# A change to a kernel

A Trainium2 kernel in Tile. Each change is traced through the code before it is run; then its result is given, and at the end why.

## The inputs

From the reference program:

~~~python
D_MODEL = 1024
BATCH = 1
SEQ = 1024
DEPTH = 1
MIX_WIDTH = D_MODEL
POOL_WIDTH = MIX_WIDTH // 2
POOL_WINDOWS = (2, 4, 8, 16)
N_POOL_GROUPS = len(POOL_WINDOWS)
POOL_GROUP_DIM = POOL_WIDTH // N_POOL_GROUPS
RET_WIDTH = MIX_WIDTH - POOL_WIDTH
RET_HEADS = 4
RET_HEAD_DIM = RET_WIDTH // RET_HEADS
RET_CHUNK = 128
ROPE_BASE = 10000.0
IN_WIDTH = POOL_WIDTH + 4 * RET_WIDTH
D_FF = 2816
EPS = 1e-6
kernel_name = "macaron_pool_retention_hybrid"
_drawn_inputs = setup_inputs
def setup_inputs(seed: int = 0) -> dict:
    key = jax.random.key(seed)
    ks = jax.random.split(key, 20)
    f32 = jnp.float32
    def nrm(k, shape, fan_in):
        return jax.random.normal(k, shape, f32) * (fan_in ** -0.5)
    def gain(k, shape):
        return 1.0 + 0.05 * jax.random.normal(k, shape, f32)
    L = DEPTH
    return {
        "x": jax.random.normal(ks[0], (BATCH, SEQ, D_MODEL), f32),
        "ffn1_norm": gain(ks[1], (L, D_MODEL)),
        "ffn1_w1": nrm(ks[2], (L, D_MODEL, D_FF), D_MODEL),
        "ffn1_w3": nrm(ks[3], (L, D_MODEL, D_FF), D_MODEL),
        "ffn1_w2": nrm(ks[4], (L, D_FF, D_MODEL), D_FF),
        "mix_norm": gain(ks[5], (L, D_MODEL)),
        "w_in": nrm(ks[6], (L, D_MODEL, IN_WIDTH), D_MODEL),
        "pool_w": nrm(ks[7], (L, N_POOL_GROUPS, POOL_GROUP_DIM, POOL_GROUP_DIM), POOL_GROUP_DIM),
        "pool_scale": gain(ks[8], (L, POOL_WIDTH)),
        "ret_norm": gain(ks[9], (L, RET_WIDTH)),
        "w_out": nrm(ks[10], (L, MIX_WIDTH, D_MODEL), MIX_WIDTH),
        "ffn2_norm": gain(ks[11], (L, D_MODEL)),
        "ffn2_w1": nrm(ks[12], (L, D_MODEL, D_FF), D_MODEL),
        "ffn2_w3": nrm(ks[13], (L, D_MODEL, D_FF), D_MODEL),
        "ffn2_w2": nrm(ks[14], (L, D_FF, D_MODEL), D_FF),
        "final_norm": gain(ks[15], (D_MODEL,)),
    }
def setup_inputs(seed=0):
    import zlib
    import numpy as np
    out = dict(_drawn_inputs(seed))
    spreads = {}
    factors = {'ret_norm': 3.411, 'ffn2_norm': 3.474}
    for name, (base, spread) in spreads.items():
        noise = np.random.default_rng([zlib.crc32(name.encode()), seed]).standard_normal(out[name].shape)
        drawn = base * np.exp(spread * noise) if base else spread * noise
        out[name] = __import__('jax').numpy.asarray(drawn.astype(out[name].dtype))
    for name, factor in factors.items():
        out[name] = (out[name] * factor).astype(out[name].dtype)
    return out
~~~

## The kernel

This version passes the check below.

~~~python
from contextlib import ExitStack
from itertools import chain
import concourse.bass as bass
import concourse.tile as tile
from concourse import mybir
from concourse._compat import with_exitstack
F32 = mybir.dt.float32
F32R = mybir.dt.float32r
AF = mybir.ActivationFunctionType
ALU = mybir.AluOpType
PSUM = bass.MemoryType.PSUM
DRAM = bass.MemoryType.DRAM
P = 128
T = 1024
D = 1024
FF = 2816
NK = D // P
NF = FF // P
HT = 512
EPS = 1e-6
HEADS = 4
WINDOWS = (2, 4, 8, 16)
CHUNKS = [list(range(a, b)) for a, b in ((0, 4), (4, 10), (10, 16), (16, 22))]
U = 512
PAD = 16
@with_exitstack
def block(ctx, tc, a):
    nc = tc.nc
    const = ctx.enter_context(tc.tile_pool(name="const", bufs=1))
    wp = ctx.enter_context(tc.tile_pool(name="wp", bufs=3))
    up = ctx.enter_context(tc.tile_pool(name="up", bufs=1))
    rp = ctx.enter_context(tc.tile_pool(name="rp", bufs=1))
    pp = ctx.enter_context(tc.tile_pool(name="pp", bufs=8, space=PSUM))
    dp = ctx.enter_context(tc.tile_pool(name="dp", bufs=1, space=DRAM))
    ones = const.tile([P, P], F32R, name="ones")
    raw = wp.tile([P, U], F32, name="raw", tag="raw")
    nc.vector.memset(raw[:, :P], 1.0)
    nc.scalar.copy(ones, raw[:, :P])
    cols = const.tile([P, 40], F32, name="cols")
    g_ffn1, g_mix, g_ffn2, g_fin = (cols[:, 8 * i:8 * i + 8] for i in range(4))
    g_ret, s_pool = cols[:, 32:36], cols[:, 36:40]
    invc = const.tile([P, 16], F32, name="invc")
    def ps(n=HT):
        t = pp.tile([P, HT], F32, name="ps", tag="ps")
        return t[:, :n]
    def split(src, hi, lo, lo_eng=None):
        nc.scalar.copy(hi, src)
        (lo_eng or nc.vector).tensor_tensor(out=lo, in0=src, in1=hi.bitcast(F32), op=ALU.subtract)
    early = {}
    def fetch(*key, into=None):
        if key not in early:
            raw = wp.tile([P, U], F32, name="raw", tag="raw")
            nc.sync.dma_start(out=raw, in_=a[key[0]][key[1:]])
            early[key] = into or tuple(wp.tile([P, U], F32R, name="w" + p, tag="w" + p) for p in "hl")
            split(raw, *early[key])
    def unit(*key, then=None):
        fetch(*key)
        if then:
            fetch(*then)
        return early.pop(key)
    def mm3(out, l, r, start, stop):
        (lh, ll), (rh, rl) = l, r
        nc.tensor.matmul(out, lh, rh, start=start, stop=False)
        nc.tensor.matmul(out, ll, rh, start=False, stop=False)
        nc.tensor.matmul(out, lh, rl, start=False, stop=stop)
    def cut(pair, *idx):
        return tuple(x[idx] for x in pair)
    def halves(n=2):
        return [slice(i * T // n, (i + 1) * T // n) for i in range(n)]
    HV = halves()
    class Norm:
        def __init__(self, tmp):
            self.tmp = tmp
            self.r = rp.tile([P, T], F32, name="r", tag="r")
        def add(self, x, sl, first):
            if first:
                nc.scalar.activation(self.r[:, sl], x, AF.Square)
                return
            sq = self.tmp.tile([P, HT], F32, name="sq", tag="t0", bufs=2)[:, :sl.stop - sl.start]
            nc.scalar.activation(sq, x, AF.Square)
            nc.vector.tensor_tensor(out=self.r[:, sl], in0=self.r[:, sl], in1=sq, op=ALU.add)
        def finish(self, sl, tmp=None):
            r = self.r[:, sl]
            s = (tmp or self.tmp).tile([P, HT], F32, name="rs", tag="t1", bufs=2)[:, :sl.stop - sl.start]
            for _ in rstd(r, D, r, s):
                pass
    def rstd(sq, n, r, s, eng=nc.vector):
        w = r.shape[-1]
        def t(tag, dt=F32):
            return rp.tile([P, HT], dt, name=tag, tag=tag)[:, :w]
        hi, lo = t("n0", F32R), t("n1", F32R)
        split(sq, hi, lo)
        yield
        o = ps(w)
        nc.tensor.matmul(o, ones, hi, start=True, stop=False)
        nc.tensor.matmul(o, ones, lo, start=False, stop=True)
        v = t("n2")
        nc.vector.tensor_scalar(out=v, in0=o, scalar1=1.0 / n, scalar2=EPS, op0=ALU.mult, op1=ALU.add)
        nc.scalar.activation(r, v, AF.Abs_reciprocal_sqrt)
        eng.tensor_tensor(out=s, in0=r, in1=r, op=ALU.mult)
        eng.tensor_tensor(out=s, in0=s, in1=v, op=ALU.mult)
        eng.tensor_scalar(out=s, in0=s, scalar1=-0.5, scalar2=1.5, op0=ALU.mult, op1=ALU.add)
        eng.tensor_tensor(out=r, in0=r, in1=s, op=ALU.mult)
    def u_tile(k, pool=up):
        return tuple(pool.tile([P, T], F32R, name=f"u{p}{k}", tag=f"u{p}{k}") for p in "hl")
    def scale_split(x, gain, hi, lo):
        nc.scalar.activation(hi, x, AF.Copy, scale=gain)
        nc.vector.scalar_tensor_tensor(
            out=lo, in0=x, scalar=gain, in1=hi.bitcast(F32), op0=ALU.mult, op1=ALU.subtract
        )
    def ffn(pool, x, u, r, w13, w2, norm, done, feed=None, after=None, last=False):
        keys, at, per = [], 0, U // P
        for fbs in CHUNKS:
            keys += [(w13, fb, w, kk) for fb in fbs for kk in range(2) for w in range(2)]
            keys += [(w2, at + i) for i in range(NK * len(fbs) // per)]
            at += NK * len(fbs) // per
        follow = dict(zip(keys, keys[1:] + [after]))
        def weights(*key):
            return unit(*key, then=follow[key])
        if feed:
            fetch(*keys[0])
            feed(0)
            follow[keys[0]] = None
        at = 0
        for ci, fbs in enumerate(CHUNKS):
            final = last and ci == len(CHUNKS) - 1
            g = {}
            for i, fb in enumerate(fbs):
                if last and i < 4:
                    g[fb] = u_tile(i)
                else:
                    g[fb] = tuple(pool.tile([P, T], F32R, name=f"g{p}{i}", tag=f"g{p}{i}") for p in "hl")
                acc = [[ps() for _ in HV] for _ in range(2)]
                for kk in range(2):
                    for w in range(2):
                        wu = weights(w13, fb, w, kk)
                        for k in range(4):
                            kb = 4 * kk + k
                            if feed and ci == i == w == 0 and kb < NK - 1:
                                feed(kb + 1)
                            st = cut(wu, slice(None), slice(k * P, k * P + P))
                            for h, sl in enumerate(HV):
                                mm3(acc[w][h], st, cut(u[kb], slice(None), sl), kb == 0, kb == NK - 1)
                    if norm:
                        norm.pop(0)()
                for h, sl in enumerate(HV):
                    s = pool.tile([P, HT], F32, name="s", tag="t0", bufs=2)
                    b = pool.tile([P, HT], F32, name="b", tag="t1", bufs=2)
                    nc.vector.tensor_tensor(out=s, in0=acc[0][h], in1=r[:, sl], op=ALU.mult)
                    nc.scalar.activation(s, s, AF.Silu)
                    nc.vector.tensor_tensor(out=b, in0=acc[1][h], in1=r[:, sl], op=ALU.mult)
                    nc.gpsimd.tensor_tensor(out=b, in0=s, in1=b, op=ALU.mult)
                    split(b, *cut(g[fb], slice(None), sl))
            tiles = [(d, fb) for d in range(NK) for fb in fbs]
            kept = {}
            def down(i):
                if i in kept:
                    return kept[i]
                if not final:
                    return weights(w2, at + i)
                if i < 3:
                    return unit(w2, at + i, then=(w2, at + i + 1) if i < 2 else None)
                if i % 2:
                    kept["u"] = u_tile(*[(4,), (5,), (6,), (7,), (0, ux)][(i - 3) // 2])
                fetch(w2, at + i, into=cut(kept["u"], slice(None), slice((i - 3) % 2 * U, (i - 3) % 2 * U + U)))
                kept[i] = unit(w2, at + i)
                return kept[i]
            runs = [[HV[0]], [slice(512, 768)], [slice(768, 1024)]] if final else [HV]
            for ri, sls in enumerate(runs):
                for i, (d, fb) in enumerate(tiles):
                    if i % per == 0:
                        wu = down(i // per)
                    if fb == fbs[0]:
                        acc = [ps(sl.stop - sl.start) for sl in sls]
                    st = cut(wu, slice(None), slice(i % per * P, i % per * P + P))
                    for o, sl in zip(acc, sls):
                        mm3(o, st, cut(g[fb], slice(None), sl), fb == fbs[0], fb == fbs[-1])
                    if fb != fbs[-1]:
                        continue
                    for o, sl in zip(acc, sls):
                        nc.vector.scalar_tensor_tensor(
                            out=x[d][:, sl], in0=o, scalar=0.5, in1=x[d][:, sl], op0=ALU.mult, op1=ALU.add
                        )
                        if ci == len(CHUNKS) - 1:
                            done(d, sl)
                    if final and (ri > 0 and d == 3 or d == NK - 1 and ri == len(runs) - 1):
                        done(None, runs[ri - 1 if d == 3 else ri][0])
            at += NK * len(fbs) // per
    h_dram = dp.tile([NK, P, T], F32, name="h_dram", tag="h_dram")
    f1 = tc.tile_pool(name="f1", bufs=1, reuse_waits="tile")
    pool = f1.__enter__()
    x = [pool.tile([P, T], F32, name=f"x{k}", tag=f"x{k}") for k in range(NK)]
    u = [u_tile(k) for k in range(NK)]
    n1 = Norm(pool)
    nc.scalar.dma_start(out=cols, in_=a["cols"])
    nc.scalar.dma_start(out=invc, in_=a["invc"])
    nc.sync.dma_start(out=x[0][:, HV[0]], in_=a["x"][0, :, HV[0]])
    def feed1(k):
        if k == 0:
            nc.sync.dma_start(out=x[0][:, HV[1]], in_=a["x"][0, :, HV[1]])
        for n in range(1, 3) if k == 0 else (2 * k + 1, 2 * k + 2):
            if n < NK:
                nc.sync.dma_start(out=x[n], in_=a["x"][n])
        for sl in HV:
            scale_split(x[k][:, sl], g_ffn1[:, k:k + 1], u[k][0][:, sl], u[k][1][:, sl])
    def norm1():
        for k in range(NK):
            for sl in HV:
                n1.add(x[k][:, sl], sl, k == 0)
        n1.finish(HV[0])
    um = []
    nm = [None]
    def done1(d, sl):
        if not um:
            um.extend(u_tile(k) for k in range(NK))
            nm[0] = Norm(pool)
        nc.gpsimd.dma_start(out=h_dram[d, :, sl], in_=x[d][:, sl])
        scale_split(x[d][:, sl], g_mix[:, d:d + 1], um[d][0][:, sl], um[d][1][:, sl])
        nm[0].add(x[d][:, sl], sl, d == 0)
    ffn(pool, x, u, n1.r, "f1_w13", "f1_w2", [norm1, lambda: n1.finish(HV[1])], done1, feed1, ("w_t", 3, 0))
    f1.__exit__(None, None, None)
    u, r = um, nm[0].r
    cr = tc.tile_pool(name="cr", bufs=1, reuse_waits="tile", side="right")
    cpool = cr.__enter__()
    ma = tc.tile_pool(name="ma", bufs=1, reuse_waits="tile")
    pool = ma.__enter__()
    cat = [None] * 8
    cosr = pool.tile([P, T], F32, name="cosr")
    sinr = pool.tile([P, T], F32, name="sinr")
    rcol = const.tile([P, NK], F32, name="rcol")
    r_dram = dp.tile([1, T], F32, name="r_dram", tag="r_dram")
    blks = [("w_t", b, kk) for b in (3, 2, 1, 0, 4, 8, 12, 5, 9, 13, 6, 10, 14, 7, 11, 15) for kk in range(2)]
    follow = dict(zip(blks, blks[1:] + [("w_o", 0, 1)]))
    follow["w_t", 12, 1] = ("w_v", 0, 0)
    follow["w_t", 14, 1] = ("w_v", 1, 0)
    def proj(blk, evac, late=None):
        acc = [ps() for _ in HV]
        for kk in range(2):
            wu = unit("w_t", blk, kk, then=follow["w_t", blk, kk])
            for k in range(4):
                kb = 4 * kk + k
                st = cut(wu, slice(None), slice(k * P, k * P + P))
                for h, sl in enumerate(HV):
                    mm3(acc[h], st, cut(u[kb], slice(None), sl), kb == 0, kb == NK - 1)
                if kb == 3 and late:
                    late()
                if kb < NK - 1:
                    yield
        for h, sl in enumerate(HV):
            evac(sl, acc[h])
        yield
    def run(gen, n=None):
        while n is None or n > 0:
            if next(gen, run) is run:
                return
            n = None if n is None else n - 1
    def proj_v(pair):
        vh = pool.tile([P, NK, 256], F32R, name="vh", tag="vh")
        vl = pool.tile([P, NK, 256], F32R, name="vl", tag="vl")
        for t0 in (0, 4):
            acc = [ps(256) for _ in range(4)]
            for q in range(4):
                last = ("w_t", 5 + 2 * pair, 0) if t0 else ("w_v", pair, 0)
                wu = unit("w_v", pair, q, then=("w_v", pair, q + 1) if q < 3 else last)
                for kb in (2 * q, 2 * q + 1):
                    rhs = cut(wu, slice(None), slice(kb % 2 * 256, kb % 2 * 256 + 256))
                    for i, o in enumerate(acc):
                        tb = t0 + i
                        mm3(o, cut(u[kb], slice(None), slice(tb * P, tb * P + P)), rhs, kb == 0, kb == NK - 1)
            for i, o in enumerate(acc):
                tb = t0 + i
                scale_split(o, rcol[:, tb:tb + 1], vh[:, tb], vl[:, tb])
        return vh, vl
    def rope(name):
        n = 2 if name == "q" else 1
        w, bufs = (HT, 3) if name == "q" else (T, 2)
        out = [
            tuple(pool.tile([P, w], F32R, name=name + p, tag=name + p, bufs=bufs) for p in "hl") for _ in range(n)
        ]
        todo = []
        def evac(sl, o):
            e = pool.tile([P, HT], F32, name="e", tag="e", bufs=2)
            f = pool.tile([P, HT], F32, name="f", tag="t1", bufs=2)
            nc.vector.tensor_tensor(out=e, in0=o, in1=cosr[:, sl], op=ALU.mult)
            nc.scalar.copy(f[0:64], o[64:128])
            nc.scalar.copy(f[64:128], o[0:64])
            nc.gpsimd.tensor_tensor(out=f, in0=f, in1=sinr[:, sl], op=ALU.mult)
            nc.gpsimd.tensor_tensor(out=e, in0=e, in1=f, op=ALU.add)
            todo.append((e, cut(out[0], slice(None), sl) if n == 1 else out[sl.start // HT]))
        def late():
            for e, pair in todo:
                split(e, *pair)
        return out, evac, late
    def gate():
        sg = pool.tile([P, T], F32, name="sg", tag="sg", bufs=2)
        def evac(sl, o):
            nc.vector.tensor_tensor(out=sg[:, sl], in0=o, in1=r[:, sl], op=ALU.mult)
            nc.scalar.activation(sg[:, sl], sg[:, sl], AF.Silu)
        return sg, evac
    acc, parts, decs = {}, {}, {}
    def scores(hd, h, j):
        if hd not in decs:
            decs[hd] = pool.tile([P, T], F32, name="dec", tag="dec", bufs=1)
            nc.sync.dma_start(out=decs[hd], in_=a["decay"][hd])
        q, k = qs[hd][h], ks[hd][0]
        at = max(0, j * P - h * HT)
        n, off = HT - at, h * HT + at - j * P
        s = ps(n)
        mm3(s, cut(k, slice(None), slice(j * P, j * P + P)), cut(q, slice(None), slice(at, HT)), True, True)
        e = pool.tile([P, HT], F32, name="p", tag="t0", bufs=2)[:, :n]
        ph = pool.tile([P, HT], F32R, name="ph", tag="ph", bufs=2)[:, :n]
        pl = pool.tile([P, HT], F32R, name="pl", tag="pl", bufs=2)[:, :n]
        nc.vector.tensor_tensor(out=e, in0=s, in1=decs[hd][:, off:off + n], op=ALU.mult)
        split(e, ph, pl)
        parts[hd, h, j] = (ph, pl), at
    def values(hd, h, j):
        if j == 0:
            acc[hd, h] = ps()
        p, at = parts.pop((hd, h, j))
        vs = slice(hd % 2 * P, hd % 2 * P + P)
        mm3(acc[hd, h][:, at:], cut(vs_of[hd // 2], slice(None), j, vs), p, j == 0, j == 4 * h + 3)
    def close(hd, h):
        if h == 0:
            if hd == HEADS - 1:
                cat[4 + hd] = u_tile(7)
            else:
                cat[4 + hd] = tuple(cpool.tile([P, T], F32R, name=f"c{p}{hd}") for p in "hl")
        sl, o = HV[h], acc.pop((hd, h))
        eng = nc.vector if hd == HEADS - 1 and h else nc.gpsimd
        sq, y, ro = (pool.tile([P, HT], F32, name=n, tag=n, bufs=1) for n in ("sq", "y", "ro"))
        nc.scalar.activation(sq, o, AF.Square)
        nc.vector.scalar_tensor_tensor(
            out=y, in0=o, scalar=g_ret[:, hd:hd + 1], in1=sgs[hd][:, sl], op0=ALU.mult, op1=ALU.mult
        )
        yield from rstd(sq, P, ro, sq, eng)
        eng.tensor_tensor(out=y, in0=y, in1=ro, op=ALU.mult)
        yield
        split(y, *cut(cat[4 + hd], slice(None), sl))
    pool_dram = dp.tile([4, P, T], F32, name="pool_dram", tag="pool_dram")
    wpu = unit("pool_w")
    def pool_in(gi):
        w = WINDOWS[gi]
        t = pool.tile([P, PAD + T], F32, name="pu", tag="vh")
        nc.vector.memset(t[:, 0:PAD], 0.0)
        out = []
        def evac(sl, o):
            nc.vector.tensor_tensor(out=t[:, PAD + sl.start:PAD + sl.stop], in0=o, in1=r[:, sl], op=ALU.mult)
            if sl is not HV[-1]:
                return
            cur, step = t, 1
            for lv in range(gi + 1):
                nxt = pool.tile([P, PAD + T], F32, name="pw", tag=("vl", "dec")[lv % 2])
                lo = 2 << lv
                nc.vector.tensor_tensor(
                    out=nxt[:, lo:], in0=cur[:, lo:], in1=cur[:, lo - step:PAD + T - step], op=ALU.add
                )
                cur, step = nxt, step * 2
            x, s = t[:, PAD:], cur[:, PAD:]
            nc.vector.tensor_tensor(out=s[:, :w], in0=s[:, :w], in1=invc[:, :w], op=ALU.mult)
            nc.vector.tensor_tensor(out=x[:, :w], in0=s[:, :w], in1=x[:, :w], op=ALU.subtract)
            nc.vector.scalar_tensor_tensor(
                out=x[:, w:], in0=s[:, w:], scalar=1.0 / w, in1=x[:, w:], op0=ALU.mult, op1=ALU.subtract
            )
            hi, lo = tuple(pool.tile([P, T], F32R, name="e" + p, tag="k" + p, bufs=2) for p in "hl")
            split(x, hi, lo)
            out.extend((hi, lo))
        return out, evac
    def pool_out(gi, e):
        for h, sl in enumerate(HV):
            o = ps()
            mm3(o, cut(wpu, slice(None), slice(gi * P, gi * P + P)), cut(e, slice(None), sl), True, True)
            s = pool.tile([P, HT], F32, name="po", tag="t0", bufs=2)
            nc.scalar.activation(s, o, AF.Copy, scale=s_pool[:, gi:gi + 1])
            nc.gpsimd.dma_start(out=pool_dram[gi, :, sl], in_=s)
    es = {}
    begun = []
    for n, gi in enumerate((3, 2, 1, 0)):
        es[gi], ev = pool_in(gi)
        begun.append(proj(gi, ev))
        run(begun[-1], NK - 1)
        if n < 2:
            nm[0].finish(HV[n], pool)
        if n > 0:
            run(chain(*begun))
            begun = []
        if n == 1:
            nc.sync.dma_start(out=cosr, in_=a["cos"])
            nc.sync.dma_start(out=sinr, in_=a["sin"])
            nc.gpsimd.tensor_tensor(out=cosr, in0=cosr, in1=r, op=ALU.mult)
            nc.gpsimd.tensor_tensor(out=sinr, in0=sinr, in1=r, op=ALU.mult)
            nc.sync.dma_start(out=r_dram, in_=r[0:1, :])
            nc.sync.dma_start(out=rcol, in_=r_dram.rearrange("o (c p) -> p (o c)", p=P))
    qs, ks, sgs, vs_of = {}, {}, {}, {}
    def heads_proj(hd):
        qs[hd], eq, late = rope("q")
        yield from proj(4 + hd, eq)
        ks[hd], ek, late_k = rope("k")
        yield from proj(8 + hd, ek, late)
        sgs[hd], eg = gate()
        yield from proj(12 + hd, eg, late_k)
    first = heads_proj(0)
    pool_out(3, es[3])
    run(first, NK)
    pool_out(2, es[2])
    run(first, NK)
    pool_out(1, es[1])
    run(first)
    vs_of[0] = proj_v(0)
    pool_out(0, es[0])
    wo = {}
    def w_out(d, kbs, then=None):
        if d not in wo:
            wo[d] = [ps() for _ in HV], {}
        acc, wus = wo[d]
        for kb in kbs:
            if kb // 4 != wus.get("at"):
                wus["at"], wus["w"] = kb // 4, unit("w_o", d, kb // 4, then=then if kb == kbs[-1] else None)
            st = cut(wus["w"], slice(None), slice(kb % 4 * P, kb % 4 * P + P))
            first = not wus.get("begun")
            wus["begun"] = True
            for h, sl in enumerate(HV):
                mm3(acc[h], st, cut(cat[kb], slice(None), sl), first, kb == kbs[-1] and kb == order[-1])
            yield
        wus.pop("at")
    order = (4, 5, 0, 1, 2, 3, 6, 7)
    def pool_back():
        for gi in range(4):
            cat[gi] = u_tile(gi)
            for sl in HV:
                raw = wp.tile([P, U], F32, name="raw", tag="raw")
                nc.sync.dma_start(out=raw, in_=pool_dram[gi, :, sl])
                split(raw, cat[gi][0][:, sl], cat[gi][1][:, sl])
                yield
    steps = [(hd, h, j) for hd in range(HEADS) for h in range(2) for j in range(4 * (h + 1))]
    closing = []
    scores(*steps[0])
    for i, (hd, h, j) in enumerate(steps):
        if h == j == 0:
            if hd < 3:
                fill = heads_proj(hd + 1)
            else:
                back = pool_back()
                fill = chain(*(w_out(d, kbs) for kbs in (order[:2], order[2:7]) for d in range(2)))
        if i + 1 < len(steps):
            scores(*steps[i + 1])
        run(fill, 2 if hd < 3 else 1)
        if hd == 3:
            run(back, 2)
        values(hd, h, j)
        closing = [(due + 2, c) if due == i and not run(c, 1) else (due, c) for due, c in closing]
        if j == 4 * h + 3:
            closing = [(i + 2, close(hd, h))] + [c for c in closing if c[0] > i]
            run(closing[0][1], 1)
            if h:
                run(fill)
                if hd == 1:
                    vs_of[1] = proj_v(1)
    fill = w_out(2, order[:7])
    for _, c in reversed(closing):
        run(fill, 3)
        run(c)
    run(fill)
    ma.__exit__(None, None, None)
    ux = ctx.enter_context(tc.tile_pool(name="ux", bufs=1, reuse_waits="tile"))
    f2 = ctx.enter_context(tc.tile_pool(name="f2", bufs=1, reuse_waits="tile"))
    y = [f2.tile([P, 2, T], F32, name=f"y{k}", tag=f"y{k}") for k in range(NK // 2)]
    x = [y[k // 2][:, k % 2] for k in range(NK)]
    for k in range(NK):
        nc.gpsimd.dma_start(out=x[k], in_=h_dram[k])
    u = [u_tile(k, up if 4 <= k < 7 else ux) for k in range(NK)]
    n2 = Norm(f2)
    for d in range(NK):
        run(w_out(d, order[7:] if d < 3 else order, ("f2_w13", 0, 0, 0) if d == NK - 1 else None))
        for h, sl in enumerate(HV):
            nc.vector.tensor_tensor(out=x[d][:, sl], in0=wo[d][0][h], in1=x[d][:, sl], op=ALU.add)
            scale_split(x[d][:, sl], g_ffn2[:, d:d + 1], u[d][0][:, sl], u[d][1][:, sl])
            n2.add(x[d][:, sl], sl, d == 0)
    cr.__exit__(None, None, None)
    pool = ctx.enter_context(tc.tile_pool(name="f3", bufs=1, reuse_waits="tile", side="right"))
    nf = [None]
    def done2(d, sl):
        if nf[0] is None:
            nf[0] = Norm(pool)
        if d is not None:
            nf[0].add(x[d][:, sl], sl, d == 0)
            return
        nf[0].finish(sl)
        for k in range(NK):
            nc.vector.scalar_tensor_tensor(
                out=x[k][:, sl], in0=x[k][:, sl], scalar=g_fin[:, k:k + 1], in1=nf[0].r[:, sl],
                op0=ALU.mult, op1=ALU.mult,
            )
            if k % 2:
                nc.sync.dma_start(out=a["out"][k - 1:k + 1, :, sl].rearrange("k p t -> p k t"), in_=y[k // 2][:, :, sl])
    ffn(pool, x, u, n2.r, "f2_w13", "f2_w2", [lambda sl=sl: n2.finish(sl) for sl in HV], done2, last=True)
def _tables(np):
    f = np.float32
    half = 64
    inv = f(1.0) / (f(10000.0) ** (np.arange(0, P, 2, dtype=f) / f(P)))
    ang = np.arange(T, dtype=f)[:, None] * inv[None, :]
    cos, sin = np.cos(ang).astype(f).T, np.sin(ang).astype(f).T
    cos2 = np.concatenate([cos, cos], 0)
    sin2 = np.concatenate([-sin, sin], 0)
    lg = np.log1p(-np.exp2(f(-5.0) - np.arange(HEADS, dtype=f))).astype(f).astype(np.float64)
    rel = np.arange(T)[None, :] - np.arange(P)[:, None]
    dec = np.exp(lg[:, None, None] * np.maximum(rel, 0)[None]) * (rel >= 0)[None] * float(P) ** -0.5
    invc = np.tile((1.0 / np.arange(1, 17)).astype(f)[None], (P, 1))
    return cos2, sin2, dec.astype(f), invc
def _arrange(np, i):
    c = np.ascontiguousarray
    def lhs(w):
        k, n = w.shape
        return c(w.reshape(2, 4, P, n // P, P).transpose(3, 0, 2, 1, 4).reshape(n // P, 2, P, U))
    def w13(w1, w3):
        return c(np.stack([lhs(w1), lhs(w3)], 1))
    def w2(w):
        b = w.reshape(NF, P, NK, P)
        out = []
        for fbs in CHUNKS:
            t = b[fbs].transpose(2, 0, 1, 3).reshape(-1, P, P)
            out.append(t.reshape(-1, 4, P, P).transpose(0, 2, 1, 3).reshape(-1, P, U))
        return c(np.concatenate(out, 0))
    w_in = i["w_in"][0]
    pool, q, k, v, g = (w_in[:, 512 * j:512 * j + 512] for j in range(5))
    wt = np.concatenate([lhs(pool), lhs(q), lhs(k), lhs(g)], 0)
    wv = v.reshape(4, 2, P, 2, 256).transpose(3, 0, 2, 1, 4).reshape(2, 4, P, U)
    colv = lambda z: z.reshape(-1, P).T
    cols = np.concatenate(
        [colv(i[n]) for n in ("ffn1_norm", "mix_norm", "ffn2_norm", "final_norm", "ret_norm", "pool_scale")], 1
    )
    cos2, sin2, dec, invc = _tables(np)
    return {
        "x": c(i["x"][0].T.reshape(NK, P, T)),
        "cols": c(cols),
        "f1_w13": w13(i["ffn1_w1"][0], i["ffn1_w3"][0]),
        "f1_w2": w2(i["ffn1_w2"][0]),
        "w_t": c(wt),
        "w_v": c(wv),
        "pool_w": c(i["pool_w"][0].transpose(1, 0, 2).reshape(P, 512)),
        "w_o": lhs(i["w_out"][0]),
        "f2_w13": w13(i["ffn2_w1"][0], i["ffn2_w3"][0]),
        "f2_w2": w2(i["ffn2_w2"][0]),
        "cos": c(cos2),
        "sin": c(sin2),
        "decay": c(dec),
        "invc": c(invc),
    }
def kernel(**inputs):
    import numpy as np
    import concourse.bacc as bacc
    from concourse.bass_utils import run_bass_kernel_spmd
    arrays = _arrange(np, {n: np.asarray(v) for n, v in inputs.items()})
    nc = bacc.Bacc("TRN2", target_bir_lowering=False, num_devices=1)
    args = {
        n: nc.dram_tensor(f"in_{n}", v.shape, mybir.dt.from_np(v.dtype), kind="ExternalInput").ap()
        for n, v in arrays.items()
    }
    args["out"] = nc.dram_tensor("out_y", (NK, P, T), F32, kind="ExternalOutput").ap()
    with tile.TileContext(nc) as tc:
        block(tc, args)
    r = run_bass_kernel_spmd(nc, [{f"in_{n}": v for n, v in arrays.items()}], core_ids=[0])
    y = r.results[0]["out_y"]
    return np.ascontiguousarray(y.reshape(D, T).T).reshape(1, T, D)
~~~

## The check

Each version is built for the chip and then run in the instruction-level simulator with its race detector on. The run must end, and the outputs must be finite and agree with the reference within bounds. A version can fail by a data race, a semaphore race, a deadlock, NaN or inf, wrong values, a read of memory that it has not written, or a refusal by the build. The simulator fills memory that was never written with NaN and refuses most reads of bytes that still belong to an earlier tile. Tile gives a tile its slot at its first write; tiles of one tag take their slots in the order in which the code first writes them, while other ready work may be reordered; a deadlock over slots is found when the kernel is built. The race detector takes semaphore waits and drains, with what follows from them, as order. Queue order serves between TensorE's matmuls and transposes, except in the row-tile case below; on another engine it does not order a compute instruction's write after an earlier compute instruction's read, whatever the distance. It also counts as data races, when nothing orders them, two engines on one PSUM bank and 32-partition quadrant, reads included; two matmuls from different row tiles of one tiling mode into one bank and quadrant; and two Pool instructions in which different Q7 cores both read or both write the same 16 partitions, the cores being counted from each operand's start partition. A wait on an engine's compute instruction covers its earlier compute instructions. Most reads of SBUF or PSUM bytes last written under another tensor's name are refused, padding included.

## Change 1, to the kernel above

~~~diff
--- before.py
+++ after.py
@@ -80,21 +80,20 @@
             nc.scalar.activation(sq, x, AF.Square)
             nc.vector.tensor_tensor(out=self.r[:, sl], in0=self.r[:, sl], in1=sq, op=ALU.add)
         def finish(self, sl, tmp=None):
-            r = self.r[:, sl]
-            s = (tmp or self.tmp).tile([P, HT], F32, name="rs", tag="t1", bufs=2)[:, :sl.stop - sl.start]
-            for _ in rstd(r, D, r, s):
+            for _ in rstd(self.r[:, sl], D, tmp or self.tmp):
                 pass
-    def rstd(sq, n, r, s, eng=nc.vector):
+    def rstd(r, n, pool, eng=nc.vector):
         w = r.shape[-1]
         def t(tag, dt=F32):
             return rp.tile([P, HT], dt, name=tag, tag=tag)[:, :w]
         hi, lo = t("n0", F32R), t("n1", F32R)
-        split(sq, hi, lo)
+        split(r, hi, lo)
         yield
         o = ps(w)
         nc.tensor.matmul(o, ones, hi, start=True, stop=False)
         nc.tensor.matmul(o, ones, lo, start=False, stop=True)
         v = t("n2")
+        s = pool.tile([P, HT], F32, name="rs", tag="t1", bufs=2)[:, :w]
         nc.vector.tensor_scalar(out=v, in0=o, scalar1=1.0 / n, scalar2=EPS, op0=ALU.mult, op1=ALU.add)
         nc.scalar.activation(r, v, AF.Abs_reciprocal_sqrt)
         eng.tensor_tensor(out=s, in0=r, in1=r, op=ALU.mult)
@@ -138,6 +137,8 @@
                             kb = 4 * kk + k
                             if feed and ci == i == w == 0 and kb < NK - 1:
                                 feed(kb + 1)
+                                if kb in (1, 2):
+                                    fetch(*keys[kb])
                             st = cut(wu, slice(None), slice(k * P, k * P + P))
                             for h, sl in enumerate(HV):
                                 mm3(acc[w][h], st, cut(u[kb], slice(None), sl), kb == 0, kb == NK - 1)
@@ -198,9 +199,8 @@
     def feed1(k):
         if k == 0:
             nc.sync.dma_start(out=x[0][:, HV[1]], in_=a["x"][0, :, HV[1]])
-        for n in range(1, 3) if k == 0 else (2 * k + 1, 2 * k + 2):
-            if n < NK:
-                nc.sync.dma_start(out=x[n], in_=a["x"][n])
+        for n in {0: (1, 2), 1: (3,), 2: (4, 5), 3: (6, 7)}.get(k, ()):
+            nc.sync.dma_start(out=x[n], in_=a["x"][n])
         for sl in HV:
             scale_split(x[k][:, sl], g_ffn1[:, k:k + 1], u[k][0][:, sl], u[k][1][:, sl])
     def norm1():
@@ -242,7 +242,7 @@
                 st = cut(wu, slice(None), slice(k * P, k * P + P))
                 for h, sl in enumerate(HV):
                     mm3(acc[h], st, cut(u[kb], slice(None), sl), kb == 0, kb == NK - 1)
-                if kb == 3 and late:
+                if kb == 5 and late:
                     late()
                 if kb < NK - 1:
                     yield
@@ -327,12 +327,12 @@
                 cat[4 + hd] = tuple(cpool.tile([P, T], F32R, name=f"c{p}{hd}") for p in "hl")
         sl, o = HV[h], acc.pop((hd, h))
         eng = nc.vector if hd == HEADS - 1 and h else nc.gpsimd
-        sq, y, ro = (pool.tile([P, HT], F32, name=n, tag=n, bufs=1) for n in ("sq", "y", "ro"))
-        nc.scalar.activation(sq, o, AF.Square)
+        y, ro = (pool.tile([P, HT], F32, name=n, tag=n, bufs=b) for n, b in (("y", 2), ("ro", 1)))
+        nc.scalar.activation(ro, o, AF.Square)
         nc.vector.scalar_tensor_tensor(
             out=y, in0=o, scalar=g_ret[:, hd:hd + 1], in1=sgs[hd][:, sl], op0=ALU.mult, op1=ALU.mult
         )
-        yield from rstd(sq, P, ro, sq, eng)
+        yield from rstd(ro, P, pool, eng)
         eng.tensor_tensor(out=y, in0=y, in1=ro, op=ALU.mult)
         yield
         split(y, *cut(cat[4 + hd], slice(None), sl))
@@ -408,21 +408,23 @@
     vs_of[0] = proj_v(0)
     pool_out(0, es[0])
     wo = {}
-    def w_out(d, kbs, then=None):
-        if d not in wo:
-            wo[d] = [ps() for _ in HV], {}
-        acc, wus = wo[d]
+    early_kb, rest = (4, 5), (0, 1, 2, 3, 6)
+    calls = [(d, kbs) for kbs in (early_kb, rest) for d in range(2)]
+    calls += [(d, range(7)) for d in (2, 3)] + [(d, (7,)) for d in range(4)] + [(d, range(NK)) for d in range(4, NK)]
+    plan = [("w_o", d, n) for d, kbs in calls for n in dict.fromkeys(kb // 4 for kb in kbs)] + [("f2_w13", 0, 0, 0)]
+    def w_out(d, kbs):
+        begun = d in wo
+        if not begun:
+            wo[d] = [ps() for _ in HV]
+        at = None
         for kb in kbs:
-            if kb // 4 != wus.get("at"):
-                wus["at"], wus["w"] = kb // 4, unit("w_o", d, kb // 4, then=then if kb == kbs[-1] else None)
-            st = cut(wus["w"], slice(None), slice(kb % 4 * P, kb % 4 * P + P))
-            first = not wus.get("begun")
-            wus["begun"] = True
+            if kb // 4 != at:
+                at, wu = kb // 4, unit(*plan.pop(0), then=plan[0])
+            st = cut(wu, slice(None), slice(kb % 4 * P, kb % 4 * P + P))
             for h, sl in enumerate(HV):
-                mm3(acc[h], st, cut(cat[kb], slice(None), sl), first, kb == kbs[-1] and kb == order[-1])
+                mm3(wo[d][h], st, cut(cat[kb], slice(None), sl), not begun, kb == NK - 1)
+            begun = True
             yield
-        wus.pop("at")
-    order = (4, 5, 0, 1, 2, 3, 6, 7)
     def pool_back():
         for gi in range(4):
             cat[gi] = u_tile(gi)
@@ -440,25 +442,28 @@
                 fill = heads_proj(hd + 1)
             else:
                 back = pool_back()
-                fill = chain(*(w_out(d, kbs) for kbs in (order[:2], order[2:7]) for d in range(2)))
+                fill = chain(*(w_out(*call) for call in calls[:4]))
         if i + 1 < len(steps):
             scores(*steps[i + 1])
+        if hd == 3:
+            run(back, 1)
         run(fill, 2 if hd < 3 else 1)
-        if hd == 3:
-            run(back, 2)
         values(hd, h, j)
-        closing = [(due + 2, c) if due == i and not run(c, 1) else (due, c) for due, c in closing]
+        for c in closing:
+            if c[0][0] == i:
+                run(c[1], 1)
+                c[0].pop(0)
+        closing = [c for c in closing if c[0]]
         if j == 4 * h + 3:
-            closing = [(i + 2, close(hd, h))] + [c for c in closing if c[0] > i]
-            run(closing[0][1], 1)
+            closing.append(([i + 2, i + (5 if hd < 2 or not h else 6)], close(hd, h)))
+            run(closing[-1][1], 1)
             if h:
                 run(fill)
                 if hd == 1:
                     vs_of[1] = proj_v(1)
-    fill = w_out(2, order[:7])
-    for _, c in reversed(closing):
-        run(fill, 3)
-        run(c)
+    fill = chain(w_out(*calls[4]), w_out(*calls[5]))
+    run(fill, 3)
+    run(closing[0][1])
     run(fill)
     ma.__exit__(None, None, None)
     ux = ctx.enter_context(tc.tile_pool(name="ux", bufs=1, reuse_waits="tile"))
@@ -470,9 +475,9 @@
     u = [u_tile(k, up if 4 <= k < 7 else ux) for k in range(NK)]
     n2 = Norm(f2)
     for d in range(NK):
-        run(w_out(d, order[7:] if d < 3 else order, ("f2_w13", 0, 0, 0) if d == NK - 1 else None))
+        run(w_out(*calls[6 + d]))
         for h, sl in enumerate(HV):
-            nc.vector.tensor_tensor(out=x[d][:, sl], in0=wo[d][0][h], in1=x[d][:, sl], op=ALU.add)
+            nc.vector.tensor_tensor(out=x[d][:, sl], in0=wo[d][h], in1=x[d][:, sl], op=ALU.add)
             scale_split(x[d][:, sl], g_ffn2[:, d:d + 1], u[d][0][:, sl], u[d][1][:, sl])
             n2.add(x[d][:, sl], sl, d == 0)
     cr.__exit__(None, None, None)
~~~

### Trace

1. The hunks, in order.
- `finish`/`rstd`: squares and result share `r`; scratch `s` is made inside `rstd`, tag `t1`, bufs 2.
- `ffn`: early `fetch(*keys[kb])` at kb 1, 2; tags `raw`, `wh`, `wl` (3 slots each).
- `feed1`: new schedule for loading `x[1..7]`.
- `proj`: `late()` moves from kb 3 to kb 5; tags `e`, `qh/ql`, `kh/kl`.
- `close`: `sq` dropped, `y` gets 2 slots, `ro` holds the squares.
- `w_out`: `calls`, `plan`, `begun`, start/stop flags.
- Step loop: `back` one per step, ahead of `fill`; new due lists; the tail opens d=2 and d=3 (tag `ps`, 8 slots).
- Last loop: `calls[6 + d]`, `wo[d][h]`.

2. `rstd`. Is `ro` overwritten before it is read? `split(r, hi, lo)` reads `ro` on ScalarE and VectorE. `nc.scalar.activation(r, v, ...)` needs `v`, which needs the matmuls on `hi` and `lo`, which need both reads. The data chain itself orders the overwrite. `s` is first written by `out=s, in0=r, in1=r`, then read. `s` and `r` are SBUF, so GpSimd may use them; PSUM `o` is read only by VectorE. `s` lives inside one stage, and rope's `f` on `t1` is consumed inside its `evac`, so neither holds a slot across a yield. Space in `ma`: `sq` gives back 2048 bytes, the second `y` takes 2048, and `t1` was already `[P, HT]` with bufs 2. Net zero.

3. Early fetches. `keys[0..3]` are (fb0,w0,kk0), (w1,kk0), (w0,kk1), (w1,kk1). `keys[0]` is fetched before `feed(0)`, kb=1 adds `keys[1]`, kb=2 adds `keys[2]`: three of three `wh` slots. Does a fourth arrive while they are held? At w=1, `unit(keys[1], then=keys[2])` finds both in `early` and fetches nothing. At kk=1, w=0, `keys[3]` is fetched; it takes the slot of `keys[0]`, whose matmuls (kb 0..3) need only `u[0..3]`. There kb is 4..7, so `kb in (1, 2)` is false. Each `raw` is released by its own `split`. Three slots suffice.

4. `feed1`. feed(0) loads the second half of x0, then x1, x2; feed(1) x3; feed(2) x4, x5; feed(3) x6, x7. feed(k) scales `x[k]`: x3 is loaded two calls before, x4 two, x7 four. All eight blocks are loaded once and ahead of their `scale_split`.

5. `late` at kb 5. The two `e` tiles of the q projection fill both slots until `late()`. The next `e` comes from `ek`, after kb 7 of the same projection, so they are free by then. `q` has 3 slots; the second half for head hd+1 needs q(hd,0), last read by `scores(hd,0,3)` at local step 2. With `run(fill, 2)` and 8 yields per projection, `late` lands at local step 6, `late_k` at step 10, both before `run(fill)` at step 11. But `scores(*steps[i + 1])` at step 11 reads q and k of head hd+1 ahead of that `run(fill)`. q was split at step 6 and k at step 10, so both are written. For head 0, `run(first)` drains both calls before `scores(*steps[0])`.

6. The closing schedule. Head hd has steps 12hd..12hd+11; closes open at 12hd+3 and 12hd+11. Stage 1 runs at once, stage 2 and stage 3 at the due steps.
- (0,0): 3, 5, 8. (0,1): 11, 13, 16. (1,0): 15, 17, 20. (1,1): 23, 25, 28.
- (2,0): 27, 29, 32. (2,1): 35, 37, 41. (3,0): 39, 41, 44. (3,1): 47, then the tail.
`y` is live from stage 1 to stage 3; overlaps are 15–16, 27–28, 39–41, never more than two, matching bufs 2. `ro`, `n0`, `n1` (one slot) end at stage 2, always before the next opening (13<15, 37<39, 41<47). After step 44 the list is empty, so `closing[0]` in the tail is (3,1), and `run` without a count takes it through the `split` into `cat[7]`.

7. Who writes `cat[kb]` before `w_out` reads it? `fill` at one trip per step: 36 d0 kb4, 37 kb5, 38 d1 kb4, 39 kb5, 40 d0 kb0, 41 kb1, 42 kb2, 43 kb3, 44 kb6, 45..47 d1 kb0..2, the rest in `run(fill)`. `back` writes cat0 at 36, 37; cat1 at 38, 39; cat2 at 40, 41; cat3 at 42, 43. The tight case is step 43: `run(back, 1)` writes the second half of cat3, and `run(fill, ...)` follows it. cat5 is complete at 28, cat6 at 41 against a read at 44. `u_tile(gi)` needs the old `u[gi]` released; its last reader, the gate projection of head 3, ends in `run(fill, 2)` at step 35.

8. `plan`. It expands to (0,1), (1,1), (0,0), (0,1), (1,0), (1,1), (2,0), (2,1), (3,0), (3,1), (0..3,1), then (4,0)..(7,1), then `f2_w13`. The head matches `follow`'s `("w_o", 0, 1)`. In `unit(*plan.pop(0), then=plan[0])` the pop is evaluated first, so `then` is the next key. `calls` has 4+2+4+4 = 14 entries, consumed as 0..3, 4, 5, 6..13, and `calls[6 + d]` carries d: index 6 is (0,(7,)), 10 is (4, range(8)), 13 is (7, range(8)). At most the current and the next weight are live. Each d sums all eight kb once: d0 gets 4,5 + 0,1,2,3,6 + 7; d3 gets 0..6 + 7.

9. Flags. `begun = d in wo` is evaluated at the generator's first trip, so `calls[2]` sees `wo[0]` and does not restart. `begun = True` comes after the loop over halves, so both banks get `start=True`. The Trainium skill, PSUM — Partial Sum Buffer, warns that a start clears the written-bits of the whole bank; each half owns its own `ps` tile, and no second start falls into an open one. Stop falls on kb 7, the last trip for every d.

10. PSUM count. During head 3: 4 banks of `wo`, one or two `acc`, one score tile, one `o`; at most 8. Tail: `run(fill, 3)` opens d2, 6 banks; `acc[3,1]` was read out in stage 1. `run(closing[0][1])` takes a seventh for `o`, freed by `v`. d3 then takes banks seven and eight. Could d3 take the last banks ahead of `o` and starve cat7? Both are tag `ps`, first written in code order, and `o` comes first. With 8 held, `calls[6]` needs no new bank; its evacuation needs `x[0]`, whose space waits only on `ma` tiles, all read by the end of the close. That frees two banks well before d4 asks. No cycle forms.

11. Weighing. No stale read, slot cycle, lost accumulation or illegal operand turned up. The riskiest new access is d3 filling all eight banks, closed by `run(closing[0][1])` standing before `run(fill)`; next is the cat3 read at step 43, closed by `run(back, 1)` preceding `run(fill, ...)`. The arithmetic is the same apart from summation order. The version is expected to pass, with a slot deadlock at build as the small remaining risk.

Verdict before the run: it passes the check (chance of passing: 88 in 100).

### Result

The version passed the check.

## Why change 1 passed

A near version read memory that it had not written, or went out of bounds:

~~~text
RuntimeError: Attempt to read data for sbuf tensor x7_89 (id: 17) accessed memory that's uninitialized
~~~

From that version to this one:

~~~diff
--- before.py
+++ after.py
@@ -200,5 +200,5 @@
         if k == 0:
             nc.sync.dma_start(out=x[0][:, HV[1]], in_=a["x"][0, :, HV[1]])
-        for n in range(1 if k == 0 else k + 2, min(k + 3, NK)):
+        for n in {0: (1, 2), 1: (3,), 2: (4, 5), 3: (6, 7)}.get(k, ()):
             nc.sync.dma_start(out=x[n], in_=a["x"][n])
         for sl in HV:
~~~

The place that the near version broke is the load schedule in `feed1`, where `x[k]` has an early second reader besides `scale_split`. `norm1` reads all eight blocks through `n1.add(x[k][:, sl], sl, k == 0)`, and `ffn` calls it by `norm.pop(0)()` at the end of `kk == 0`. By then `feed(kb + 1)` has run only for kb 0..3, so only feed(0) to feed(4) have been traced. The rule comes from the code: every `x[n]` load must be issued by feed(4), since Tile orders a read only after writes traced before it.

The line that keeps this is `{0: (1, 2), 1: (3,), 2: (4, 5), 3: (6, 7)}`: `x[7]` is loaded in feed(3), one call early. The kernel before the change met the same bound, with `2 * k + 1` giving 7 at k = 3.

The near version used `range(1 if k == 0 else k + 2, min(k + 3, NK))`: feed(0) loads 1 and 2, then 3, 4, 5, 6 follow in feed(1) to feed(4), and 7 only in feed(5), at kb 4. That still precedes the `scale_split` in feed(7), but follows `norm1`. The only read of `x[7]` traced before that load is the `Square` in `Norm.add`, on a tile with no write yet, which matches "x7_89 ... accessed memory that's uninitialized". The message names the tile, not the instruction. The chip was not run.

The trace in hindsight. The recounted due steps, the `fill`/`back` timetable, `late` at local steps 6 and 10, and the 14 `calls` hold. Step 4 closed its risk on the weaker test: "ahead of their `scale_split`" is also true of the near version, which failed. It missed `norm1`, which reads `x[7]` after feed(4); the load in feed(3) is what closes it. Step 11 accordingly left this read out of its ranking. Step 10's "waits only on `ma` tiles" rested on a guess about `reuse_waits="tile"`, whose placement is not printed. The pass settles the slot-deadlock doubt at build and the cat3 read at step 43.

To carry over. When a change spreads input loads over later calls, list every reader of each tile, callbacks such as `norm.pop(0)()` included, and check the last load against the earliest reader in traced order, not only the reader next to the load.
